# A change to a kernel

A Trainium2 kernel in raw Bass. Each change is traced through the code before it is run; then its result is given, and at the end why.

## The inputs

From the reference program:

~~~python
D_MODEL = 2048
BATCH = 1
SEQ = 256
DEPTH = 1
DEC_BATCH = 8
DEC_SEQ = 1
PAST_LEN = 2048
PAGE_SIZE = 128
NSA_HEADS = 16
NSA_KV_HEADS = 2
NSA_GROUP = NSA_HEADS // NSA_KV_HEADS
NSA_DH = 64
CMP_BLOCK = 32
CMP_STRIDE = 16
CMP_SPAN = CMP_BLOCK // CMP_STRIDE
CMP_HIDDEN = 64
SEL_BLOCK = 64
SEL_TOPK = 16
SEL_FORCE = 1.0e6
NSA_WINDOW = 512
DIL_PAIRS = ((128, 1), (512, 4), (2048, 16))
DIL_GROUPS = len(DIL_PAIRS)
DIL_HPG = 4
DIL_HEADS = DIL_GROUPS * DIL_HPG
DIL_DH = 128
ROPE_THETA = 500000.0
ROPE_FRACTION = 4
RMS_EPS = 1e-6
D_FF = ((8 * D_MODEL + 3 * 256 - 1) // (3 * 256)) * 256
Q_BLOCK = 128
NEG_INF = -1e30
NSA_Q_W = NSA_HEADS * NSA_DH
NSA_KV_W = 3 * 2 * NSA_KV_HEADS * NSA_DH
NSA_GATE_W = 3 * NSA_HEADS
DIL_QKV_W = 3 * DIL_HEADS * DIL_DH
MERGE_W = 2 * D_MODEL
PROJ_W = NSA_Q_W + NSA_KV_W + NSA_GATE_W + DIL_QKV_W + MERGE_W
DIL_OUT_W = DIL_HPG * DIL_DH
kernel_name = 'adaln_nsa_dilated_parallel_decoder_step'
~~~

The reference program's inputs, by name, type and shape:

~~~text
x_prompt: float32 [1, 256, 2048]
x_sample: float32 [8, 1, 2048]
cache_cmp_kv: float32 [1, 160, 128, 2, 2, 64]
cache_sel_kv: float32 [1, 160, 128, 2, 2, 64]
cache_win_kv: float32 [1, 8, 512, 2, 2, 64]
cache_dil1_kv: float32 [1, 8, 128, 2, 4, 128]
cache_dil2_kv: float32 [1, 8, 512, 2, 4, 128]
cache_dil3_kv: float32 [1, 8, 2048, 2, 4, 128]
page_table: int32 [8, 16]
c_prompt: float32 [1, 2048]
c_sample: float32 [8, 2048]
w_ada: float32 [1, 2048, 12288]
b_ada: float32 [1, 12288]
norm1_g: float32 [1, 2048]
w_in: float32 [1, 2048, 10544]
cmp_w1: float32 [1, 2, 32, 64, 64]
cmp_w2: float32 [1, 2, 64, 64]
cmp_pe: float32 [1, 2, 32, 64]
w_br_nsa: float32 [1, 1024, 2048]
w_br_dil: float32 [1, 512, 2048]
w_out: float32 [1, 2048, 2048]
norm2_g: float32 [1, 2048]
w_gate: float32 [1, 2048, 5632]
w_up: float32 [1, 2048, 5632]
w_down: float32 [1, 5632, 2048]
normf_g: float32 [2048]
~~~

## The kernel

This version passes the check below. Parts that the changes do not touch are left out, as marked.

~~~python
from contextlib import ExitStack
import numpy as np
import concourse.bass as bass
import concourse.mybir as mybir
from concourse.alu_op_type import AluOpType as ALU
F32 = mybir.dt.float32
F32R = mybir.dt.float32r
I32 = mybir.dt.int32
U32 = mybir.dt.uint32
ACT = mybir.ActivationFunctionType
AX = mybir.AxisListType
P = 128
# ... lines 13 to 37 left out
CW = 256
# ... lines 39 to 45 left out
for _n, _w in (("ident", P), ("ones", P), ("part8", 8), ("cos_nsa", T), ("sin_nsa", T),
# ... lines 47 to 55 left out
def constants():
# ... lines 57 to 61 left out
    put("ident", np.eye(P))
# ... lines 63 to 78 left out
    add = [np.where(m, 0.0, NEG) for m in ok]
# ... lines 80 to 89 left out
    b2, j8 = row[:32] // 16, np.arange(B)
    newmask = [np.where(j8[None, :] == 2 * bp + b2[:, None], 0.0, NEG) for bp in range(4)]
# ... lines 92 to 115 left out
class Signal:
    def __init__(self, sem, seen):
        self.sem, self.seen, self.marks, self.n = sem, seen, {}, 0
    def mark(self, *key, by=1):
        self.n += by
        if key:
            assert key not in self.marks, key
            self.marks[key] = self.n
        return self.sem, by
    def at(self, *key):
        if self.seen is None:
            return self.sem, 1
        return self.sem, self.seen[key]
    def last(self):
        return self.sem, self.n
INS = {"x_prompt": (1, TP, D), "x_sample": (B, 1, D), "cache_cmp_kv": (1, 160, PAGE, 2, KVH, DH),
       "cache_sel_kv": (1, 160, PAGE, 2, KVH, DH), "cache_win_kv": (1, B, WIN, 2, KVH, DH),
# ... lines 133 to 146 left out
def program(nc, i_, o_, ctx, seen):
# ... lines 148 to 150 left out
    def signal(name):
        signals[name] = Signal(sem(name), None if seen is None else seen[name])
        return signals[name]
    WORDS = 53192
    mem_at = -(-nc.sbuf_base // 32) * 32
    mem = ctx.enter_context(nc.sbuf_tensor("mem", [P, WORDS], F32))
# ... lines 157 to 162 left out
    def part(words, at=None):
# ... lines 164 to 174 left out
    ident, ones = const("ident"), const("ones")
# ... lines 176 to 242 left out
    def at(a, words):
        return mem[:, a:a + words]
# ... lines 245 to 248 left out
    c_sample = at(z_tmv.take(CONST["before"][0] - CONST_P), CONST["before"][0] - CONST_P)
    qb = at(z_tmv.take(B * 32), B * 32).rearrange("p (b r) -> p b r", r=32)
    qz = at(z_tmv.take(DHEADS * 64), DHEADS * 64).rearrange("p (j x) -> p j x", x=64)
    dqnew = at(z_tmv.take(96), 96).rearrange("p (j b) -> p j b", b=B)
    dknew = at(z_tmv.take(96), 96).rearrange("p (j b) -> p j b", b=B)
    knew = at(z_tmv.take(16), 16).rearrange("p (j b) -> p j b", b=B)
    pcmp, ptc = at(z_tmv.take(P), P), at(z_tmv.take(P), P)
    imp = at(z_tmv.take(4 * NSEL), 4 * NSEL)
    ranks = at(z_tmv.take(4 * NSEL), 4 * NSEL).rearrange("p (j i) -> p j i", i=NSEL)
    selx = at(z_tmv.take(P), P).rearrange("p (c j) -> p c j", c=4)
    am = at(z_tmv.take(P), P).rearrange("p (c j) -> p c j", c=4)
    gx = at(z_tmv.take(192), 192)
    gate12 = at(z_tmv.take(12), 12).rearrange("p (c r) -> p c r", r=3)
    stat_m, stat_d = (at(z_tmv.take(8), 8).rearrange("p (c r) -> p c r", r=2) for n in range(2))
    stat_n = at(z_tmv.take(2), 2)
    dstat = at(z_tmv.take(8), 8)
    st_m, st_w = (at(z_tmv.take(32), 32) for n in range(2))
    first = z_dqk.a
# ... lines 267 to 273 stand in the diff
    PTs = [at(z_const.take(PTW), PTW) for n in range(2)]
    Sw = at(z_at.take(256), 256).rearrange("p (c u r h) -> p c u r h", c=4, u=2, r=2)
    oR = at(z_at.take(2048), 2048).rearrange("p (c u r f) -> p c u r f", c=4, u=2, r=2)
    st_e = at(z_const.take(P), P)
    KSB = [z_tmp.take(512) for n in range(2)] + [z_tmn.take(512) for n in range(3)] + [z_dqk2.take(512) for n in range(2)]
    kcS, vcS = (at(CMP0 + n * B * P, B * P).rearrange("p (b n) -> p b n", n=P) for n in range(2))
    Ed, PTd = S[0][:, 0:408], PTs[0][:, 0:6 * P]
    oRd = [at(KSB[2], 1024).rearrange("p (b f) -> p b f", f=P), at(KSB[0], P)]
    USES = 16
    def g_slot(w):
        return (slot3, ring0, ring0 + SLOT, ring0 + 2 * SLOT, xT0)[w % 5]
    def page(b):
        return at(g_slot(b), SLOT).rearrange("p (t f) -> p t f", f=CW)
# ... lines 287 to 292 stand in the diff
    xs8 = gT[:, 0:B].unsqueeze(1)
    mT = mem[:, region:region + KT * T].rearrange("p (j t) -> p j t", t=T)
    fT = mem[:, region:region + FT * T].rearrange("p (j t) -> p j t", t=T)
    fourth = region + FT * T
    assert fourth + SLOT <= WORDS
    spare = fourth + SLOT
    dead_consts = CONST["cos_nsa"][0]
    def tiles_at(*runs):
        return [a + j * T for a, n in runs for j in range(n)]
    ffn_high = [spare + 2048, spare + 4096 + 4 * T, spare, dead_consts]
    h_high = tiles_at((oN0, 12), (spare + 4096, 4))
    siluP = part(KT * 32).rearrange("p (k c) -> p k c", c=32)
    ADA_PARTS, ADA_K = 6, 2
    ADA_STEPS = KT // ADA_K
    NA = ADA_PARTS * ADA_STEPS
    ADA_FIRST, ADA_LAST = 2, 3
    NA1, NA2 = ADA_FIRST * ADA_STEPS, ADA_LAST * ADA_STEPS
    X_OF_STEP = [a * 5 // 4 for a in range(NA1)]
# ... lines 311 to 354 left out
    kv_kept = nc.dram_tensor("kv_kept", (P, 2 * B * P), F32, kind="Internal").ap()
    x_kept = nc.dram_tensor("x_kept", (P, KT * T), F32, kind="Internal").ap()
    x_all = mem[:, xT0:xT0 + KT * T]
    pages = ctx.enter_context(nc.sbuf_tensor("pages", [P, B], I32))
    runs = ctx.enter_context(nc.sbuf_tensor("runs", [P, B], U32))
    bank = [ctx.enter_context(nc.psum_tensor(f"bank{n}", [P, 512], F32)) for n in range(8)]
    const_loaded = sem("const_loaded")
    pe_, act_, dve_ = signal("pe_step"), signal("act_step"), signal("dve_step")
    outs_stored = signal("outs_stored")
    stage_stored = [signal(f"stage{s}_stored") for s in range(2)]
    cmp_stored, rows_stored = signal("cmp_stored"), signal("rows_stored")
    sample_const, order_loaded = sem("sample_const"), sem("order_of_blocks_loaded")
    slot_in = [signal(f"sample_slot{s}_in") for s in range(5)]
    slot_pages = [signal(f"sample_slot{s}_pages_in") for s in range(5)]
    const_rest, c_loaded, x_loaded, vec_loaded = sem("const_rest"), sem("c_loaded"), sem("x_loaded"), sem("vec_loaded")
    pages_loaded = sem("pages_loaded")
    cmp_loaded = sem("compression_weights_loaded")
    x_stored, x_back = sem("x_stored"), sem("x_back")
# ... lines 373 to 379 stand in the diff
    mg_sig, mg_kept = sem("merge_sigmoids"), sem("merge_kept")
    mg_t = sem("merge_products")
    wo_high, wo_low, wo_half = sem("wout_high_parts"), sem("wout_low_parts"), sem("wout_halves_used")
    wo_t, wo_kept = sem("wout_products"), sem("wout_kept")
    ff_silu, ff_kept = sem("ffn_silu"), sem("ffn_kept")
    ff_high, ff_low, ff_half = sem("ffn_high_parts"), sem("ffn_low_parts"), sem("ffn_halves_used")
    nf_sq, nf_sum, nf_total = sem("last_norm_squares"), sem("last_norm_summed"), sem("last_norm_total")
    dn_high, dn_low, dn_half = sem("down_high_parts"), sem("down_low_parts"), sem("down_halves_used")
    dn_t, dn_kept = sem("down_products"), sem("down_kept")
    w_ld = {ph: [sem(f"{ph}_loaded{s}") for s in range(4)] for ph in ("merge", "wout", "ffn", "down")}
    w_ada, w_in, w_out = i_["w_ada"][0], i_["w_in"][0], i_["w_out"][0]
    w_gate, w_up, w_down = i_["w_gate"][0], i_["w_up"][0], i_["w_down"][0]
    w_bn, w_bd = i_["w_br_nsa"][0], i_["w_br_dil"][0]
    def rows(w, c, n=CW):
        return w[:, c].rearrange("(k p) n -> p k n", p=P)
    def head_rows(kv, c):
        return w_bn[kv * G * DH:(kv + 1) * G * DH, c].rearrange("(k d) n -> d k n", d=DH)
    CHUNKS = [(C_GATE, 48)] + [(C_KV + P * j, P) for j in range(6)] + [(P * j, P) for j in range(8)] \
# ... lines 398 to 417 left out
    UNITS = [("d", qt, h) for h in range(HG) for qt in range(QT)] + [("n", qt, g) for g in range(G) for qt in range(QT)]
    ND = HG * QT
    NU = len(UNITS)
# ... lines 421 to 423 left out
    TURN_AT = {10: ADA_LAST, 21: ADA_LAST + 1, NU + 1: ADA_LAST + 2}
    assert NF == 3 * ADA_STEPS and max(PART_END) == NU - 2
# ... lines 426 to 435 left out
    def _(sp):
        sp.dma_start(c_rows[0:1, :], i_["c_prompt"]).then_inc(c_loaded, 16)
        sp.dma_start(c_rows[1:1 + B, :], i_["c_sample"]).then_inc(c_loaded, 16)
        sp.dma_start(c_all[:, 0:CONST_A], i_["const"][:, 0:CONST_A]).then_inc(const_loaded, 16)
        sp.dma_start(x_tm, i_["x_prompt"][0].rearrange("(q p) f -> p q f", p=P)).then_inc(x_loaded, 16)
        sp.dma_start(x_ts[0:B, :], i_["x_sample"].rearrange("b o f -> (b o) f")).then_inc(x_loaded, 16)
        def ada_load(a):
            part_, step = a // ADA_STEPS, a % ADA_STEPS
            sp.dma_start(ada_block(a),
                         w_ada[step * ADA_K * P:(step + 1) * ADA_K * P, part_ * D:(part_ + 1) * D].rearrange("(k p) n -> p k n", p=P))\
                .then_inc(*ada_in[ada_slot(a)].mark("w", a, by=16))
        for a in range(NA1):
            if a == 3:
                sp.dma_start(c_all[:, CONST_A:CONST_P], i_["const"][:, CONST_A:CONST_P]).then_inc(const_rest, 16)
# ... lines 450 to 452 left out
        for c, (col, n) in enumerate(CHUNKS):
# ... lines 454 to 457 left out
            sp.dma_start(chunk_piece(chunk_low(c), c, F32), rows(w_in, slice(col, col + n))).then_inc(*proj_in[c % 4].mark("proj", c, by=16))
# ... lines 459 to 471 left out
        for a in range(NA2 + 1, NA2 + 4):
            sp.wait_ge(*pe_.at("acc", NT - 2 if a == NA2 + 1 else NT - 1))
            ada_load(a)
        for a in range(NA2 + 4, NA):
            sp.wait_ge(*pe_.at("ada", a - 4))
            ada_load(a)
            if a == NA2 + 13:
                sp.wait_ge(*dve_.at("sample_q"))
                before_at = CONST["before"][0]
                sp.dma_start(c_sample, i_["const"][:, CONST_P:before_at]).then_inc(sample_const, 16)
                sp.dma_start(before_c, i_["const"][:, before_at:CONST_W]).then_inc(order_loaded, 16)
        def dil_load(w):
            kv, q = (w - 8) // 4, w % 4
            sp.wait_ge(*pe_.at("used", w - 5))
            for b in (2 * q, 2 * q + 1):
                for g, (_, d) in enumerate(DIL):
                    src = i_[f"cache_dil{g + 1}_kv"][0, b].rearrange("(n r) s h d -> n r s (h d)", r=d)[:, 0, kv]
# ... lines 489 to 497 stand in the diff
            dil_load(w)
        def merge_load(s, col):
            if s < 2:
                sp.dma_start(slot(s), rows(w_in, bass.ds(col, CW))).then_inc(w_ld["merge"][s], 16)
            else:
                for kv in range(KVH):
                    sp.dma_start(slot(2)[kv * DH:(kv + 1) * DH, 0:8, :], head_rows(kv, slice(0, CW))).then_inc(w_ld["merge"][2], 16)
                sp.dma_start(slot(2)[:, 8:12, :], rows(w_bd, slice(0, CW))).then_inc(w_ld["merge"][2], 16)
        for s in range(3):
            sp.wait_ge(*pe_.at("used", 11 + s))
            merge_load(s, (C_MERGE, C_MERGE + D, 0)[s])
        sp.wait_ge(*pe_.at("used", 14))
        sp.dma_start(x_all, x_kept).then_inc(x_back, 16)
        with sp.Fori(1, 8) as i:
            cols = [sp.snap(i * CW + C_MERGE), sp.snap(i * CW + (C_MERGE + D))]
            sp.wait_ge(mg_half, i * 6 - 4)
            merge_load(0, cols[0])
# ... lines 515 to 544 left out
        for k in range(0, KT, 4):
# ... lines 546 to 548 left out
            sp.dma_start(o_["y_prompt"][0].rearrange("(q p) f -> p q f", p=P)[:, :, cols], y_tm[:, :, cols])\
                .then_inc(*outs_stored.mark(by=16))
        sp.dma_start(o_["y_sample"].rearrange("b o f -> (b o) f"), y_ts[0:B, :]).then_inc(*outs_stored.mark("y", by=16))
# ... lines 552 to 557 left out
    def _(pool):
        def first_gathers():
            for u in range(B):
                if u:
                    pool.wait_ge(*pe_.at(*{1: ("siluT",), 2: ("xT", KT - 1)}.get(u, ("used0", u - 2))))
                src = i_["cache_cmp_kv"][0].rearrange("n (j t) s h d -> (n j) (t s h d)", j=8)
                pool.indirect_dma_start(first_page(u), None, src, bass.IndirectOffsetOnAxis(runs[:, u:u + 1], 0))\
                    .then_inc(*pages_in[u % 3].mark("use", u, by=16))
        def selected_gathers():
            for w in range(B):
                if w == 0:
                    pool.wait_ge(*dve_.at("sample_q"))
                elif w < 5:
# ... lines 571 to 573 left out
                src = i_["cache_sel_kv"][0].rearrange("n (j t) s h d -> (n j) (t s h d)", j=8)
                pool.indirect_dma_start(at(g_slot(w), SLOT), None, src, bass.IndirectOffsetOnAxis(runs[:, w:w + 1], 0))\
                    .then_inc(*slot_pages[w % 5].mark("use", w, by=16))
        def copies(name, n, c, parts=1):
            src, dst = i_[f"cache_{name}_kv"][0], o_[f"s_{name}"][0]
# ... lines 579 to 586 left out
        for c in range(B):
            for z, a in copies("dil2", 512, c):
                pool.wait_ge(mg_half, 1 + 6 * c)
                pool.dma_start(z, a).then_inc(*caches_copied.mark(by=16))
        for c in range(B):
            pool.wait_ge(wo_half, 1 + 2 * c)
            for name, n in (("dil1", 128), ("win", WIN)):
                for z, a in copies(name, n, c):
                    pool.dma_start(z, a).then_inc(*caches_copied.mark(by=16))
        for c in range(B):
            for eighth, (z, a) in enumerate(copies("dil3", 2048, c, 8)):
# ... lines 598 to 602 left out
                pool.dma_start(z, a).then_inc(*caches_copied.mark(*(("all",) if (c, eighth) == (B - 1, 7) else ()), by=16))
    @block.tensor
    def _(pe):
        mm, turn = nc.tensor.matmul, nc.tensor.transpose
        pe.wait_ge(const_loaded, 16)
        pe.wait_ge(c_loaded, 2 * 16)
        for k in range(KT):
            last = turn(bank[0][:, 9 * k:9 * k + 9], c_rows[0:9, k * P:(k + 1) * P], ident[0:9, 0:9])
        last.then_inc(*pe_.mark("siluT"))
        pe.wait_ge(x_loaded, 2 * 16)
        for k in range(KT):
# ... lines 614 to 616 left out
            for q in range(QT):
                turn(z[:, q * P:(q + 1) * P], x_tm[:, q, k * P:(k + 1) * P], ident)
            turn(z[:, TP:T], x_ts[0:B, k * P:(k + 1) * P], ident[0:B, 0:B]).then_inc(*pe_.mark("xT", k))
        pe.wait_ge(vec_loaded, 4 * 16)
        turn(bank[1][:, 0:96], vec_rows[0:96, 0, :], ident[0:96, 0:96])
        turn(bank[1][:, 96:144], vec_rows[0:48, 1, :], ident[0:48, 0:48]).then_inc(*pe_.mark("vecT"))
# ... lines 623 to 636 left out
        def ada(a):
# ... lines 638 to 640 left out
            elif step == 0 and part_ not in (0, ADA_LAST):
# ... lines 642 to 649 left out
        def ada_turn(part_):
# ... lines 651 to 653 left out
            for f in range(4):
                last = turn(ada_banks(part_)[1][:, f * P:(f + 1) * P], ada_row(part_)[:, f * P:(f + 1) * P], ident)
            last.then_inc(*pe_.mark("ada_turn", part_))
        NX = 4 * B
        def sample_compress(x):
            if x < NX:
                b, kv, eighth = x // 4, x % 4 // 2, x % 2
                if x % 4 == 0:
                    pe.wait_ge(*pages_in[b % 3].at("use", b))
                page = first_page(b).rearrange("p (t f) -> p t f", f=CW)
                for half, e in enumerate((act_, dve_)):
                    if x >= 2:
                        pe.wait_ge(*e.at("cx", x - 2))
                    for t in range(4):
                        last = turn(bank[4 + 2 * (x % 2) + half][:, t * P:(t + 1) * P],
                                    page[:, 8 * eighth + 4 * half + t, kv * P:(kv + 1) * P], ident)
# ... lines 670 to 702 left out
        def token_major(n):
# ... lines 704 to 708 left out
            for q in range(QT):
                turn(bank[6 + n % 2][:, q * P:(q + 1) * P], source(n)[:, q * P:(q + 1) * P], ident)
            turn(bank[6 + n % 2][0:B, TP:TP + P], source(n)[:, TP:T], ident).then_inc(*pe_.mark("tm", n))
        for n in range(NT + 2):
# ... lines 713 to 755 left out
            if n == 1:
                pe.wait_ge(*act_.at("raw", 0))
                for q in range(QT):
                    turn(bank[6][:, q * 48:(q + 1) * 48], tmp[0:48, 0, q * P:(q + 1) * P], ident[0:48, 0:48])
                turn(bank[6][0:B, 128:176], tmp[0:48, 0, TP:T], ident[0:48, 0:48]).then_inc(*pe_.mark("gateT"))
# ... lines 761 to 785 left out
        def probs(u):
# ... lines 787 to 789 left out
            for n, (c, _) in enumerate(blocks(u)):
                last = turn(bank[2 + n // 4][:, (n % 4) * P:(n % 4 + 1) * P], E[:, u % 2, c:c + P], ident)
# ... lines 792 to 819 left out
        def cmp_turns(qt):
            pe.wait_ge(*(act_.at("cmp_pt", 0) if qt else dve_.at("cmp_p")))
            for g in range(G):
                last = mm(bank[7][g % 2 * DH:g % 2 * DH + 2 * NBP, g // 2 * P:(g // 2 + 1) * P],
                          cmp_p[:, qt, 2 * g:2 * g + 2, :].rearrange("p x n -> p (x n)"), ident, start=True, stop=True)
# ... lines 825 to 828 left out
        for u in range(NU + 2):
            if u < NU:
# ... lines 831 to 841 left out
            if 1 <= u <= NU:
# ... lines 843 to 845 left out
            if u in TURN_AT:
                if TURN_AT[u] == ADA_LAST + 1:
                    pe.wait_ge(*dve_.at("am"))
                    pe.wait_ge(*act_.at("cpt"))
                ada_turn(TURN_AT[u])
            if u == 14:
# ... lines 852 to 855 left out
                for b2 in range(2):
                    for c in range(4):
                        mm(bank[7][32 * c:32 * c + 32, 0:NBS], qb[:, 2 * c + b2, :], kcS[:, 2 * c + b2, 0:NBS],
                           start=(b2 == 0), stop=(b2 == 1))
                pe.wait_ge(*dve_.at("gx"))
                mm(bank[7][:, P:P + 192], const("rowsel2")[0:B, :], gx[0:B, :], start=True, stop=True).then_inc(*pe_.mark("cs"))
            if u == 16:
                pe.wait_ge(*dve_.at("cp"))
                mm(bank[7][0:H, 0:NBS], const("group"), pcmp[:, 0:NBS], start=True, stop=True).then_inc(*pe_.mark("imp"))
            if u == 17:
                pe.wait_ge(*dve_.at("cpg"))
                turn(bank[7][0:NBS, P:2 * P], pcmp[:, 0:NBS], ident).then_inc(*pe_.mark("cpt"))
            if u == 19:
                pe.wait_ge(*dve_.at("sel"))
                pe.wait_ge(*act_.at("cpt"))
                mm(bank[7][:, 2 * P:3 * P], const("spread")[0:H, :], selx[0:H].rearrange("p c j -> p (c j)"), start=True, stop=True)\
                    .then_inc(*pe_.mark("spread"))
        def copier(y):
            return (act_, dve_)[y % 5 % 2]
        def turn_keys(b):
            for i in range(5):
                y = 5 * b + i
# ... lines 878 to 897 stand in the diff
            for g in range(4):
                mm(bank[2][32 * g:32 * g + 32, 0:P], qb[:, b, :], key_buffer(5 * b + 4)[:, g * P:(g + 1) * P],
                   start=(b2 == 0), stop=(b2 == 1 and g > 0))
            mm(bank[2][0:32, P:P + 2 * B], qb[:, b, :], knew.rearrange("p j b -> p (j b)"), start=False, stop=(b2 == 1))\
                .then_inc(*pe_.mark("ks", b))
        def pair_probs(c):
            pe.wait_ge(*act_.at("se", c))
            if c:
                pe.wait_ge(*act_.at("pt", "s", c - 1))
                pe.wait_ge(*dve_.at("pt", "s", c - 1))
            for t in range(4):
                last = turn(bank[6][:, t * P:(t + 1) * P], S[c % 2][:, t * P:(t + 1) * P], ident)
            last.then_inc(*pe_.mark("spt", c))
            turn(bank[3][:, 0:P], S[c % 2][:, 528:656], ident)
            for r in range(2):
                last = turn(bank[3][0:B, (1 + r) * P:(2 + r) * P], S[c % 2][:, 512 + r * B:520 + r * B], ident)
            last.then_inc(*pe_.mark("spw", c))
        def pair_values(c):
            pe.wait_ge(*act_.at("pt", "s", c))
            pe.wait_ge(*dve_.at("pt", "s", c))
# ... lines 918 to 929 stand in the diff
                              start=False, stop=True)
                last.then_inc(*pe_.mark("used", b))
                pe_.marks["win_used", b] = pe_.n
        NZ = NG * B
        def dil_keys(z):
            b, g = z // NG, z % NG
            w = 8 + b // 2
# ... lines 937 to 954 stand in the diff
                          key_buffer(40 + z)[:, h * P:(h + 1) * P], start=(z == 0), stop=(z == NZ - 1))
            last.then_inc(*pe_.mark("sz", z))
        def dil_steps(z0, z1):
            for z in range(z0, z1):
                dil_keys(z)
                if z:
                    dil_scores(z - 1)
        pe.wait_ge(*act_.at("o", NU - 1))
        pe.wait_ge(*dve_.at("max", NU - 1))
        pe.wait_ge(*dve_.at("mod", ADA_PARTS - 1))
        for b in range(B):
            turn_keys(b)
            if b % 2 == 0 and b:
                pair_probs(b // 2 - 1)
            key_scores(b)
            if b % 2 == 0 and b:
                pair_values(b // 2 - 1)
# ... lines 972 to 974 left out
        turn(bank[2][0:8, 0:P], stat_m.rearrange("p c r -> p (c r)"), ident)
        turn(bank[2][0:8, P:2 * P], stat_d.rearrange("p c r -> p (c r)"), ident).then_inc(*pe_.mark("stats"))
# ... lines 977 to 980 left out
        turn(bank[2][:, 2 * P:2 * P + 8], st_e[0:8, :], ident[0:8, 0:8]).then_inc(*pe_.mark("weights"))
# ... lines 982 to 997 left out
        for g in range(NG):
            last = turn(bank[6][:, g * P:(g + 1) * P], Ed[:, g * P:(g + 1) * P], ident)
        last.then_inc(*pe_.mark("dpt", 0))
        for g in range(NG):
            last = turn(bank[3][0:B, g * P:(g + 1) * P], Ed[:, 384 + g * B:384 + (g + 1) * B], ident)
        last.then_inc(*pe_.mark("dpt", 1))
        pe.wait_ge(*act_.at("PTd"))
        for b in range(B):
            w = 12 + b // 2
            if b % 2 == 0:
                pe.wait_ge(*slot_in[w % 5].at("use", w))
            for g in range(NG):
                for h in range(HG):
                    last = mm(bank[1 + b // 4][32 * h:32 * h + 32, b % 4 * P:(b % 4 + 1) * P], PTd[:, g * P + 32 * h:g * P + 32 * h + 32],
                              dil_rows(1, b, g)[:, h * P:(h + 1) * P], start=(g == 0), stop=(g == NG - 1))
# ... lines 1013 to 1021 left out
        heads = ident.rearrange("p (h r) -> p r h", r=RD)
# ... lines 1023 to 1040 left out
        def merge(i, first):
            for s in range(3):
                for f in range(2):
# ... lines 1044 to 1049 left out
                    elif not first and f == 0:
# ... lines 1051 to 1066 left out
        for i in range(2):
            for s in range(4):
                for f in range(2):
# ... lines 1070 to 1073 left out
                    elif n == 2:
# ... lines 1075 to 1129 left out
        for k in range(KT):
# ... lines 1131 to 1134 left out
            for q in range(QT):
                turn(z[:, q * P:(q + 1) * P], hT[:, k, q * P:(q + 1) * P], ident)
            turn(z[0:B, TP:TP + P], hT[:, k, TP:T], ident).then_inc(*pe_.mark("y", k))
# ... lines 1138 to 1147 left out
    def _(act):
        A, cp = nc.scalar.activation, nc.scalar.copy
        act.dma_start(pages[:], i_["pages"]).then_inc(pages_loaded, 16)
        act.dma_start(vec_rows[0:96, 0, :], i_["b_ada"][0].rearrange("(j f) -> j f", f=P)).then_inc(vec_loaded, 16)
        for n, v in enumerate((i_["norm1_g"][0], i_["norm2_g"][0], i_["normf_g"])):
            act.dma_start(vec_rows[KT * n:KT * (n + 1), 1, :], v.rearrange("(j f) -> j f", f=P)).then_inc(vec_loaded, 16)
        act.dma_start(cmp_all, i_["cmp_all"]).then_inc(cmp_loaded, 16)
        act.wait_ge(*pe_.at("siluT"))
        A(c_sig, bank[0][:, 0:KT * 9], ACT.Sigmoid).then_inc(*act_.mark("sig"))
        for k in range(KT + 1):
            if k < KT and k % 2 == 0:
                act.wait_ge(*pe_.at("xT", k))
                cp(xT[:, k, :], bank[2 + k % 4][:, 0:T]).then_inc(*act_.mark("xT", k))
# ... lines 1161 to 1165 left out
        def ada_out(part_):
# ... lines 1167 to 1169 left out
            cp(ada_row(part_), ada_banks(part_)[0][:, :]).then_inc(*act_.mark("ada_row", part_))
# ... lines 1171 to 1173 left out
        cp(peb[0:64, :], bank[1][0:64, 0:2]).then_inc(*act_.mark("peb"))
        def weights_high(n):
# ... lines 1176 to 1180 left out
            cp(chunk_piece(chunk_high(n), n, F32R), chunk_piece(chunk_low(n), n, F32)).then_inc(*act_.mark("w_high", n))
        NX = 4 * B
        for x in range(NX + 3):
# ... lines 1184 to 1188 left out
            if x < NX:
                act.wait_ge(*pe_.at("cx", x, 0))
                for h, l in PARTS:
                    cp(pair_columns(x, 0, h, l), turned_tokens(x, 0, h, l)).then_inc(*act_.mark(*(("cx", x) if (h, l) == (1, 1) else ())))
            for k in norm_tiles(x):
                act.wait_ge(*act_.at("h", "n1", k))
                cp(half_tile(n1_high[k]), hT[:, k, :]).then_inc(*act_.mark("n1_high", k))
            if x in (NX - 3, NX - 2):
                weights_high(x - NX + 3)
            if x >= 4 and x % 4 == 0:
                b = x // 4 - 1
                act.wait_ge(*pe_.at("hid", b))
                cp(cbsh[0:64].rearrange("p (j n) -> p j n", j=4)[:, :, 0:NBS],
# ... lines 1202 to 1205 left out
            if x >= 5 and x % 4 == 1:
                b = x // 4 - 1
                act.wait_ge(*pe_.at("kvc", b))
                cp(kcS0[:, b, 0:NBS], bank[2][:, 0:NBS]).then_inc(*act_.mark())
                cp(vcS0[0:NBS, b, :], bank[2][0:NBS, P:2 * P]).then_inc(*act_.mark("kvc", b))
# ... lines 1211 to 1225 left out
        def tm(n):
# ... lines 1227 to 1234 left out
            elif kind == "dv":
# ... lines 1236 to 1241 left out
            cp(dst, zq).then_inc(*act_.mark())
            cp(tmS[0:B, row, :], z[0:B, TP:TP + P]).then_inc(*act_.mark("tm", n))
            if kind == "dk" and j % 2:
# ... lines 1245 to 1247 left out
                if g == 0:
                    act.dma_start(o[:, 0, hh:hh + 2, :].rearrange("t h d -> t (h d)"), stage[:, u, 1, :])\
                        .then_inc(*stage_stored[u].mark(by=16))
                else:
                    act.dma_start(o[:, 0, hh:hh + 2, :].rearrange("(q p) h d -> p q (h d)", p=P), stage[:, u, :, :])\
                        .then_inc(*stage_stored[u].mark(*(("last",) if j >= DHEADS - 4 else ()), by=16))
            if kind == "v":
                act.wait_ge(*act_.last())
                name = ("cmp", "sel", "win")[j]
                act.dma_start(o_["p_" + name][0, 0].rearrange("(q p) s h d -> p q (s h d)", p=P),
                              tmN[:, :, 2 * j:2 * j + 2, :].rearrange("p q j f -> p q (j f)"))\
                    .then_inc(*(cmp_stored.mark("p_cmp", by=16) if j == 0 else rows_stored.mark(by=16)))
                dst = o_["s_" + name][0, :, 0] if j < 2 else o_["s_win"][0, :, WIN - 1]
                act.dma_start(dst.rearrange("b s h d -> b (s h d)"),
                              tmS[0:B, 2 * j:2 * j + 2, :].rearrange("p j f -> p (j f)")).then_inc(*rows_stored.mark(by=16))
            if kind == "dv" and j % HG == HG - 1:
# ... lines 1264 to 1266 left out
                if g == 0:
                    act.dma_start(o.rearrange("t h d -> t (h d)"), tmV[:, 1, 0:HG, :].rearrange("p j f -> p (j f)"))\
                        .then_inc(*rows_stored.mark(by=16))
                else:
                    act.dma_start(o.rearrange("(q p) h d -> p q (h d)", p=P),
                                  tmV[:, :, g * HG:(g + 1) * HG, :].rearrange("p q j f -> p q (j f)"))\
                        .then_inc(*rows_stored.mark(by=16))
                for kv in range(2):
                    r = 6 + kv * DHEADS + g * HG
                    act.dma_start(o_[f"s_dil{g + 1}"][0, :, DIL[g][0] - 1, kv].rearrange("b h d -> b (h d)"),
                                  tmS[0:B, r:r + HG, :].rearrange("p j f -> p (j f)"))\
                        .then_inc(*rows_stored.mark(*(("all",) if (g, kv) == (NG - 1, 1) else ()), by=16))
        for n in range(NT + 2):
            if n < NT:
# ... lines 1281 to 1283 left out
                if n >= 3:
# ... lines 1285 to 1287 left out
                    elif kind in ("v", "dv"):
# ... lines 1289 to 1294 left out
                cp(tmp[0:m, n % 3, :], bank[acc_bank(n)][0:m, 0:T]).then_inc(*act_.mark("raw", n))
# ... lines 1296 to 1302 left out
            if n == 13:
                act.wait_ge(*pe_.at("hid", "p"))
                cp(pbsh[0:64, :, 0:NBP], bank[6][64:128, 0:64].rearrange("p (j n) -> p j n", j=4)[:, :, 1:NBP + 1])\
# ... lines 1306 to 1312 left out
            if n == 16:
                act.wait_ge(*pe_.at("kvc", "p"))
                cp(kcP[:, 0:NBP], bank[7][:, 0:NBP]).then_inc(*act_.mark("kvc", "p"))
# ... lines 1316 to 1322 left out
        def pt_copy(u):
# ... lines 1324 to 1327 left out
            for c in range(0, tiles_, 4):
                w = min(4, tiles_ - c) * P
                cp(PT[c // 4][:, 0:w], bank[2 + c // 4][:, 0:w]).then_inc(*act_.mark(*(("pt", u) if c + 4 >= tiles_ else ())))
        def o_copy(u):
# ... lines 1332 to 1334 left out
            cp((oN if kind == "n" else oD)[:, h, qt * P:(qt + 1) * P], z[:, 0:P]).then_inc(*act_.mark("o", u))
        for u in range(NU + 2):
            if u - 1 in PART_END:
                ada_out(PART_END[u - 1])
            if u < NU:
# ... lines 1340 to 1354 left out
            if 1 <= u <= NU:
                pt_copy(u - 1)
            if u >= 2:
                o_copy(u - 2)
            if u == 1:
                act.wait_ge(*dve_.at("cmp_m"))
                A(cmp_p, cmp_p, ACT.Exp, scale=SC_N).then_inc(*act_.mark("cmp_e"))
            if u in (3, 4):
                act.wait_ge(*pe_.at("cmp_t", u - 3))
                for base in (0, DH):
                    r = slice(base, base + 2 * NBP)
                    cp(cmp_pt[r, u - 3, :], bank[7][r, :]).then_inc(*act_.mark(*(("cmp_pt", u - 3) if base else ())))
            if u == 15:
                act.wait_ge(*dve_.at("cm"))
                A(pcmp[:, 0:NBS], bank[7][:, 0:NBS], ACT.Exp, bias=stat_n[:, 1:2], scale=SC_N,
                  accum_out=dstat[:, 0:1]).then_inc(*act_.mark("ce"))
            if u == 17:
                act.wait_ge(*pe_.at("cpt"))
                cp(ptc[0:NBS, :], bank[7][0:NBS, P:2 * P]).then_inc(*act_.mark("cpt"))
        def keys_copy(b, i):
            y = 5 * b + i
# ... lines 1376 to 1382 stand in the diff
              accum_out=stat_d[:, c, 0:1]).then_inc(*act_.mark())
            A(S[c % 2][:, 520:656], S[c % 2][:, 520:656], ACT.Exp, bias=stat_n[:, 1:2], scale=SC_N,
              accum_out=stat_d[:, c, 1:2]).then_inc(*act_.mark("se", c))
        def probs_copy(c):
            act.wait_ge(*pe_.at("spt", c))
            if c >= 2:
                act.wait_ge(*pe_.at("used", 2 * c - 3))
            cp(PTs[c % 2][:, 0:4 * P], bank[6][:, :]).then_inc(*act_.mark("pt", "s", c))
        def values_copy(c):
            act.wait_ge(*pe_.at("used", 2 * c + 1))
            cp(oR[:, c].rearrange("p u r f -> p (u r f)"), bank[7][:, :]).then_inc(*act_.mark("oR", c))
# ... lines 1394 to 1400 stand in the diff
            keys_copy(b, 2)
            if b % 2 == 0 and b:
                exponentials(b // 2 - 1)
            keys_copy(b, 4)
            if b % 2 == 0 and b:
                probs_copy(b // 2 - 1)
                values_copy(b // 2 - 1)
        for z in range(0, NG * B, 2):
            if z == 4:
                exponentials(3)
            if z == 6:
                probs_copy(3)
            if z == 10:
                values_copy(3)
            if z == 12:
                act.wait_ge(*dve_.at("stats"))
                A(st_e[0:8, :], st_e[0:8, :], ACT.Exp, scale=SC_N).then_inc(*act_.mark("weights"))
            dil_copy(z)
# ... lines 1419 to 1422 left out
        for kv in range(2):
            r = slice(kv * DH, (kv + 1) * DH)
            cp(oN[r, :, TP:T], bank[7][r, 0:P].rearrange("p (b h) -> p h b", b=B)[:, kv * G:(kv + 1) * G, :])\
                .then_inc(*act_.mark(*(("oN",) if kv else ())))
        act.wait_ge(*pe_.at("dpt", 0))
        cp(PTd[:, 0:3 * P], bank[6][:, 0:3 * P]).then_inc(*act_.mark("PTd"))
        def high(a, buffer, f, k_tiles, done):
            raw = piece(a, SLOT, F32)[:, 0:k_tiles * CW].rearrange("p (k n) -> p k n", n=CW)[:, :, f * P:(f + 1) * P]
            cp(half_chunk(buffer, k_tiles), raw).then_inc(done, 1)
        xs = [hT[:, k, :] for k in range(KT)] + [oN[:, k, :] for k in range(8)] + [oD[:, k, :] for k in range(4)]
        sig = tmp
        def inputs_high(tiles_):
            for k in tiles_:
                cp(half_tile(x_high[k]), xs[k]).then_inc(*act_.mark("x_high", k))
# ... lines 1437 to 1440 left out
        cp(oRd[0][:, 0:4, :].rearrange("p b f -> p (b f)"), bank[1][:, :]).then_inc(*act_.mark())
        inputs_high(range(8, KT))
        act.wait_ge(*pe_.at("pvN"))
        cp(oRd[1], bank[3][:, 3 * P:4 * P]).then_inc(*act_.mark("oRd"))
        high(slot_at(0), merge_high[1], 1, KT, mg_high)
        act.wait_ge(*pe_.at("oTd"))
        cp(oD[:, :, TP:T], bank[7][:, 0:RD].rearrange("p (b h) -> p h b", b=B)).then_inc(*act_.mark("oD"))
# ... lines 1448 to 1477 left out
        for n in range(16):
# ... lines 1479 to 1483 left out
            elif n:
                act.wait_ge(mg_half, 45 + n)
            high(slot_at(s), wout_high[n % 4], f, KT, wo_high)
            if n < 2:
                if n == 0:
                    act.wait_ge(mg_half, 46)
                for k in (range(KT - 2), range(KT - 2, KT))[n]:
                    act.wait_ge(mg_kept, k + 1)
                    cp(half_tile(x_high[k]), mT[:, k, :]).then_inc(*act_.mark("m_high", k))
# ... lines 1493 to 1523 left out
        def hidden_high(s, tiles_):
            for k in tiles_:
                cp(half_tile(f_high[s * KD + k]), fT[:, s * KD + k, :]).then_inc(*act_.mark(f"f_high{s}", k))
# ... lines 1527 to 1551 left out
        for k in range(0, KT, 2):
            act.wait_ge(*pe_.at("y", k))
            z = bank[k % 8]
            cp(y_tm[:, :, k * P:(k + 1) * P], z[:, 0:TP].rearrange("p (q f) -> p q f", q=QT)).then_inc(*act_.mark())
            cp(y_ts[0:B, k * P:(k + 1) * P], z[0:B, TP:TP + P]).then_inc(*act_.mark("y", k))
    @block.vector
    def _(dve):
# ... lines 1559 to 1571 left out
        for k in range(KT + 3):
# ... lines 1573 to 1579 left out
            elif k > 4:
# ... lines 1581 to 1647 left out
        def norm(tag, g, shift):
# ... lines 1649 to 1651 left out
            elif tag == "n2":
# ... lines 1653 to 1737 left out
        def select(u):
# ... lines 1739 to 1741 left out
            if u == 9:
# ... lines 1743 to 1745 left out
                v.memset(qb, 0.0).then_inc(*dve_.mark())
# ... lines 1747 to 1752 left out
                for kv in range(2):
                    r = slice(kv * DH, (kv + 1) * DH)
                    for b2 in range(2):
                        v.tensor_copy(qb[r, b2:B:2, 16 * b2 + G * kv:16 * b2 + G * kv + G],
                                      qK[r, :, TP + b2:T:2].rearrange("p g b -> p b g")).then_inc(*dve_.mark())
# ... lines 1758 to 1770 left out
            if u == 15:
# ... lines 1772 to 1774 left out
                v.tensor_scalar(pcmp[:, 0:NBS], pcmp[:, 0:NBS], dstat[:, 0:1], None, ALU.mult).then_inc(*dve_.mark("cp"))
# ... lines 1776 to 1788 left out
                link(v.tensor_tensor(rk[0:H], rk[0:H], const("before")[0:H].rearrange("p (j i) -> p j i", i=NSEL), ALU.mult))
# ... lines 1790 to 1797 left out
            if u == 19:
                dve.wait_ge(*pe_.at("spread"))
                v.tensor_scalar(am, bank[7][:, 2 * P:3 * P].rearrange("p (c j) -> p c j", c=4), -1.0, -NEG, ALU.add, ALU.mult)\
                    .then_inc(*dve_.mark("am"))
# ... lines 1802 to 1826 left out
        for u in range(NU):
# ... lines 1828 to 1838 left out
            if kind == "n":
                mask = const("causal")[:, 0:P] if qt == 0 else const("causal")[:, P:3 * P]
                for kv in range(KVH):
                    for x in (2 * kv, 2 * kv + 1):
                        v.tensor_tensor_reduce(e[:, x * W:(x + 1) * W], bank[kv][:, x % 2 * W:(x % 2 + 1) * W], mask, 1.0, -3e38,
# ... lines 1844 to 1857 left out
            else:
                mask = const("dilmask")[:, 0:3 * P] if qt == 0 else const("dilmask")[:, 3 * P:9 * P]
                v.tensor_tensor_reduce(e[:, 0:2 * W], bank[0][:, 0:2 * W], mask[:, 0:2 * W], 1.0, -3e38, ALU.add, ALU.max,
                                       mx[:, 0:1]).then_inc(*dve_.mark())
                v.tensor_tensor_reduce(e[:, 2 * W:3 * W], bank[1][:, 0:W], mask[:, 2 * W:3 * W], 1.0, -3e38, ALU.add, ALU.max,
                                       mx[:, 1:2]).then_inc(*dve_.mark("max", u))
                dve.wait_ge(*dve_.last())
                link(v.tensor_tensor(mx[:, 0:1], mx[:, 0:1], mx[:, 1:2], ALU.max))
                v.tensor_scalar(nm[:, 0:1], mx[:, 0:1], -SC_D, None, ALU.mult).then_inc(*dve_.mark("nm", u, 0))
                whole(WHOLE[u:u + 1])
                dve.wait_ge(*act_.at("e", u, 0))
                link(v.reciprocal(den[:, 0:1], den[:, 0:1]))
                v.tensor_scalar(e[:, 0:3 * W], e[:, 0:3 * W], den[:, 0:1], None, ALU.mult).then_inc(*dve_.mark("p", u))
            if u - 1 in TURN_AT:
                ada_mod(TURN_AT[u - 1])
            if u < ND:
                compressed(u)
            select(u)
        ada_mod(ADA_PARTS - 1)
        def softmax(c):
            s_ = S[c % 2]
            dve.wait_ge(*pe_.at("ks", 2 * c + 1))
            if c >= 2:
                dve.wait_ge(*pe_.at("spw", c - 2))
            v.memset(s_[:, 512:528], NEG).then_inc(*dve_.mark())
# ... lines 1883 to 1889 stand in the diff
            dve.wait_ge(*dve_.last())
            v.tensor_reduce(stat_m[:, c, 0:1], s_[:, 0:520], AX.X, ALU.max).then_inc(*dve_.mark())
            link(v.tensor_reduce(stat_m[:, c, 1:2], s_[:, 520:656], AX.X, ALU.max))
            if c:
                dve.wait_ge(*act_.at("se", c - 1))
            v.tensor_scalar(stat_n, stat_m[:, c, :], -SC_N, None, ALU.mult).then_inc(*dve_.mark("snm", c))
        def keys_copy(b, i):
            y = 5 * b + i
# ... lines 1898 to 1904 stand in the diff
                dve.wait_ge(*pe_.at("used", 2 * c - 3))
            v.tensor_copy(PTs[c % 2][:, 4 * P:5 * P], bank[3][:, 0:P]).then_inc(*dve_.mark())
            v.tensor_copy(PTs[c % 2][0:B, 5 * P:7 * P], bank[3][0:B, P:3 * P]).then_inc(*dve_.mark("pt", "s", c))
# ... lines 1908 to 1914 stand in the diff
            keys_copy(b, 3)
            if b % 2 == 0 and b:
                probs_copy(b // 2 - 1)
            if b % 2:
                softmax(b // 2)
        for z in range(1, NG * B, 2):
            if z == 7:
                probs_copy(3)
                dve.wait_ge(*pe_.at("stats"))
                link(v.tensor_reduce(st_m[0:8, :], bank[2][0:8, 0:P].rearrange("p (g c) -> p c g", g=4), AX.X, ALU.max))
                v.tensor_tensor(st_e[0:8].rearrange("p (g c) -> p g c", g=4), bank[2][0:8, 0:P].rearrange("p (g c) -> p g c", g=4),
                                st_m[0:8].unsqueeze(1).broadcast_to([8, 4, 32]), ALU.subtract).then_inc(*dve_.mark("stats"))
            if z == 13:
                dve.wait_ge(*act_.at("weights"))
                part_sums = S[1][0:8, 0:P]
                link(v.tensor_tensor(part_sums, st_e[0:8, :], bank[2][0:8, P:2 * P], ALU.mult))
                link(v.tensor_reduce(st_w[0:8, :], part_sums.rearrange("p (g c) -> p c g", g=4), AX.X, ALU.add))
                link(v.reciprocal(st_w[0:8, :], st_w[0:8, :]))
# ... lines 1933 to 2116 left out
        def down(i, u, before, kept_before=True, very_first=False):
# ... lines 2118 to 2143 left out
def kernel(**inputs):
# ... lines 2145 to 2147 left out
    for _ in range(2):
# ... lines 2149 to 2151 left out
        ins["const"] = nc.dram_tensor("in_const", (P, CONST_W), F32, kind="ExternalInput").ap()
# ... lines 2153 to 2163 left out
~~~

## The check

Each version is built for the chip and then run in the instruction-level simulator with its race detector on. The run must end, and the outputs must be finite and agree with the reference within bounds. A version can fail by a data race, a semaphore race, a deadlock, NaN or inf, wrong values, a read of memory that it has not written, or a refusal by the build. The simulator fills memory that was never written with NaN and refuses most reads of bytes that still belong to an earlier tile.

## Change 1, to the kernel above

~~~diff
--- before.py
+++ after.py
@@ -267,7 +267,8 @@
     before_c, rk = at(z_dqk.take(NSEL * NSEL), NSEL * NSEL), at(z_dqk.take(NSEL * NSEL), NSEL * NSEL).rearrange("p (j i) -> p j i", i=NSEL)
     z_dqk2 = Zone(first, z_dqk.end - first)
     win_at = [z_dqk2.take(1024), z_qk.take(1024), z_qk.take(1024)]
-    win = [at(a, 1024).rearrange("p (t f) -> p t f", t=4) for a in win_at]
+    win_k = [at(a, 512).rearrange("p (t f) -> p t f", t=4) for a in (win_at[0] + 512, win_at[2] + 512)]
+    win_v = [at(a, 512).rearrange("p (t f) -> p t f", t=4) for a in (win_at[0], win_at[1], win_at[1] + 512, win_at[2])]
     SW = 656
     S = [at(z_qk.take(SW), SW), at(z_const.take(SW), SW)]
     PTW = 4 * P + P + 2 * P
@@ -287,6 +288,10 @@
     def dil_rows(kv, b, g):
         a = g_slot(8 + 4 * kv + b // 2) + b % 2 * 1536 + g * 512
         return at(a, 512)
+    def key_bank(y):
+        return bank[(4, 5, 0)[y % 3]]
+    def dil_bank(z):
+        return bank[(5, 4, 1)[z % 3]]
     def key_buffer(y):
         return at(KSB[y % 7], 512)
     prod = mem[:, region + KT * T:region + (KT + 4) * T].rearrange("p (j t) -> p j t", t=T)
@@ -373,7 +378,8 @@
     kv_stored, kv_loaded = sem("compressed_kv_stored"), sem("compressed_kv_loaded")
     proj_in = [signal(f"projection_weights{s}_in") for s in range(4)]
     pages_in = [signal(f"pages{s}_in") for s in range(3)]
-    win_in = [signal(f"window{s}_in") for s in range(3)]
+    win_k_in = [signal(f"window_keys{s}_in") for s in range(2)]
+    win_v_in = [signal(f"window_values{s}_in") for s in range(4)]
     caches_copied = signal("caches_copied")
     ada_in = [signal(f"ada_weights{s}_in") for s in range(4)]
     mg_high, mg_low, mg_half = sem("merge_high_parts"), sem("merge_low_parts"), sem("merge_halves_used")
@@ -489,9 +495,12 @@
                     sp.dma_start(dil_rows(kv, b, g), src)\
                         .then_inc(*slot_in[w % 5].mark(*(("use", w) if (b % 2, g) == (1, NG - 1) else ()), by=16))
         for b in range(B):
-            sp.wait_ge(*(dve_.at("am") if b == 0 else pe_.at("s", NU - 1) if b < 3 else pe_.at("win_used", b - 3)))
-            sp.dma_start(win[b % 3], i_["cache_win_kv"][0, b].rearrange("(p t) s h d -> p t (s h d)", t=4))\
-                .then_inc(*win_in[b % 3].mark("use", b, by=16))
+            rows_of_window = i_["cache_win_kv"][0, b].rearrange("(p t) s h d -> p t s (h d)", t=4)
+            sp.wait_ge(*(dve_.at("am") if b == 0 else pe_.at("s", NU - 1) if b == 1 else pe_.at("ky", 5 * b - 6)))
+            sp.dma_start(win_k[b % 2], rows_of_window[:, :, 0, :]).then_inc(*win_k_in[b % 2].mark("use", b, by=16))
+            if b >= 4:
+                sp.wait_ge(*pe_.at("win_used", b - 4))
+            sp.dma_start(win_v[b % 4], rows_of_window[:, :, 1, :]).then_inc(*win_v_in[b % 4].mark("use", b, by=16))
             if b >= 6:
                 dil_load(b + 2)
         for w in range(B + 2, USES):
@@ -878,20 +887,20 @@
                 if i == 0:
                     pe.wait_ge(*slot_pages[b % 5].at("use", b))
                 if i == 4:
-                    pe.wait_ge(*win_in[b % 3].at("use", b))
-                if y >= 2:
-                    pe.wait_ge(*copier(y - 2).at("ky", y - 2))
+                    pe.wait_ge(*win_k_in[b % 2].at("use", b))
+                if y >= 3:
+                    pe.wait_ge(*copier(y - 3).at("ky", y - 3))
                 for t in range(4):
-                    last = turn(bank[4 + y % 2][:, t * P:(t + 1) * P],
-                                page(b)[:, 4 * i + t, 0:P] if i < 4 else win[b % 3][:, t, 0:P], ident)
+                    last = turn(key_bank(y)[:, t * P:(t + 1) * P],
+                                page(b)[:, 4 * i + t, 0:P] if i < 4 else win_k[b % 2][:, t, :], ident)
                 last.then_inc(*pe_.mark("ky", y))
         def key_scores(b):
             c, b2 = b // 2, b % 2
-            if b2 == 0 and c >= 2:
-                pe.wait_ge(*dve_.at("smask", c - 2))
+            if b2 == 0 and c:
+                pe.wait_ge(*dve_.at("smask", c - 1))
             pe.wait_ge(*dve_.at("ky", 5 * b + 3))
             for g in range(4):
-                mm(bank[c % 2][32 * g:32 * g + 32, :], qb[:, b, :], key_buffer(5 * b + g), start=(b2 == 0), stop=(b2 == 1))
+                mm(bank[1][32 * g:32 * g + 32, :], qb[:, b, :], key_buffer(5 * b + g), start=(b2 == 0), stop=(b2 == 1))
             if b2 == 0 and c:
                 pe.wait_ge(*dve_.at("swin", c - 1))
             pe.wait_ge(*act_.at("ky", 5 * b + 4))
@@ -918,12 +927,13 @@
             if c:
                 pe.wait_ge(*act_.at("oR", c - 1))
             for b in (2 * c, 2 * c + 1):
+                pe.wait_ge(*win_v_in[b % 4].at("use", b))
                 for r in range(2):
                     z = (b % 2 * 2 + r) * P
                     probs_ = PTs[c % 2][:, r * 4 * P:(4 - 3 * r) * P + r * 4 * P]
                     for t in range(4 if r == 0 else 1):
                         for g in range(4):
-                            values = page(b)[:, 4 * g + t, P:2 * P] if r == 0 else win[b % 3][:, g, P:2 * P]
+                            values = page(b)[:, 4 * g + t, P:2 * P] if r == 0 else win_v[b % 4][:, g, :]
                             mm(bank[7][32 * g:32 * g + 32, z:z + P], probs_[:, t * P + 32 * g:t * P + 32 * g + 32], values,
                                start=(t == 0), stop=(g > 0 and t == 3 - 3 * r))
                     last = mm(bank[7][0:32, z:z + P], PTs[c % 2][0:B, (5 + r) * P:(5 + r) * P + 32], tmS[0:B, 2 * (r + 1) + 1, :],
@@ -937,18 +947,20 @@
             if g == 0 and b % 2 == 0:
                 pe.wait_ge(*slot_in[w % 5].at("use", w))
             if z < 2:
-                pe.wait_ge(*copier(38 + z).at("ky", 38 + z))
+                pe.wait_ge(*copier(37 + 2 * z).at("ky", 37 + 2 * z))
+            elif z == 2:
+                pe.wait_ge(*dve_.at("smask", 3))
             else:
-                pe.wait_ge(*(act_, dve_)[z % 2].at("kz", z - 2))
+                pe.wait_ge(*(act_, dve_)[(z - 3) % 2].at("kz", z - 3))
             for h in range(HG):
-                last = turn(bank[4 + z % 2][:, h * P:(h + 1) * P], dil_rows(0, b, g)[:, h * P:(h + 1) * P], ident)
+                last = turn(dil_bank(z)[:, h * P:(h + 1) * P], dil_rows(0, b, g)[:, h * P:(h + 1) * P], ident)
             last.then_inc(*pe_.mark("kz", z))
             if g == NG - 1 and b % 2:
                 pe_.marks["used", w] = pe_.n
         def dil_scores(z):
             b, g = z // NG, z % NG
             if z == 0:
-                pe.wait_ge(*dve_.at("smask", 2))
+                pe.wait_ge(*copier(38).at("ky", 38))
             pe.wait_ge(*(act_, dve_)[z % 2].at("kz", z))
             for h in range(HG):
                 last = mm(bank[0][32 * h:32 * h + B, g * P:(g + 1) * P], qz[:, g * HG + h, 8 * b:8 * b + 8],
@@ -1376,7 +1388,7 @@
             act.wait_ge(*pe_.at("ky", y))
             if y >= 7:
                 act.wait_ge(*pe_.at("ks", (y - 7) // 5))
-            cp(key_buffer(y), bank[4 + y % 2][:, :]).then_inc(*act_.mark("ky", y))
+            cp(key_buffer(y), key_bank(y)[:, :]).then_inc(*act_.mark("ky", y))
         def exponentials(c):
             act.wait_ge(*dve_.at("snm", c))
             A(S[c % 2][:, 0:520], S[c % 2][:, 0:520], ACT.Exp, bias=stat_n[:, 0:1], scale=SC_N,
@@ -1394,7 +1406,7 @@
         def dil_copy(z):
             act.wait_ge(*pe_.at("kz", z))
             act.wait_ge(*(pe_.at("ks", B - 1) if z < 7 else pe_.at("sz", z - 7)))
-            cp(key_buffer(40 + z), bank[4 + z % 2][:, :]).then_inc(*act_.mark("kz", z))
+            cp(key_buffer(40 + z), dil_bank(z)[:, :]).then_inc(*act_.mark("kz", z))
         act.wait_ge(*pe_.at("pv", NU - 1))
         for b in range(B):
             keys_copy(b, 0)
@@ -1883,7 +1895,7 @@
             mask = am[:, c, :].unsqueeze(1).unsqueeze(3).broadcast_to([P, 4, 32, 4])
             dve.wait_ge(*dve_.last())
             v.tensor_tensor(s_[:, 0:512].rearrange("p (t j k) -> p t j k", t=4, k=4),
-                            bank[c % 2][:, :].rearrange("p (t j k) -> p t j k", t=4, k=4), mask, ALU.add).then_inc(*dve_.mark("smask", c))
+                            bank[1][:, :].rearrange("p (t j k) -> p t j k", t=4, k=4), mask, ALU.add).then_inc(*dve_.mark("smask", c))
             v.tensor_tensor(s_[0:32, 512:528], bank[2][0:32, P:P + 2 * B], const("newmask")[0:32, 16 * c:16 * c + 16], ALU.add)\
                 .then_inc(*dve_.mark())
             v.tensor_copy(s_[:, 528:656], bank[2][:, 0:P]).then_inc(*dve_.mark("swin", c))
@@ -1898,7 +1910,7 @@
             dve.wait_ge(*pe_.at("ky", y))
             if y >= 7:
                 dve.wait_ge(*pe_.at("ks", (y - 7) // 5))
-            v.tensor_copy(key_buffer(y), bank[4 + y % 2][:, :]).then_inc(*dve_.mark("ky", y))
+            v.tensor_copy(key_buffer(y), key_bank(y)[:, :]).then_inc(*dve_.mark("ky", y))
         def probs_copy(c):
             dve.wait_ge(*pe_.at("spw", c))
             if c >= 2:
@@ -1908,7 +1920,7 @@
         def dil_copy(z):
             dve.wait_ge(*pe_.at("kz", z))
             dve.wait_ge(*(pe_.at("ks", B - 1) if z < 7 else pe_.at("sz", z - 7)))
-            v.tensor_copy(key_buffer(40 + z), bank[4 + z % 2][:, :]).then_inc(*dve_.mark("kz", z))
+            v.tensor_copy(key_buffer(40 + z), dil_bank(z)[:, :]).then_inc(*dve_.mark("kz", z))
         dve.wait_ge(*pe_.at("pv", NU - 1))
         for b in range(B):
             keys_copy(b, 1)
~~~

### Trace

1. The hunks in order.
 - Zones: three `win` buffers of 1024 words become two `win_k` and four `win_v` of 512 words.
 - `key_bank(y)` = banks 4, 5, 0 by y%3; `dil_bank(z)` = banks 5, 4, 1 by z%3.
 - Signals: `win_in` (3) becomes `win_k_in` (2) and `win_v_in` (4).
 - SP: two window DMAs per b, with new waits.
 - PE `turn_keys`: bank from `key_bank`, wait on the copier of y-3 instead of y-2, source `win_k`.
 - PE `key_scores`: always bank 1, wait on `smask` c-1.
 - PE `pair_values`: waits `win_v_in`, reads `win_v`.
 - PE `dil_keys`/`dil_scores`: new banks and first-trip waits.
 - ACT and DVE `keys_copy`, `dil_copy`, and DVE `softmax`: banks follow.

2. Window zones. `win_k` takes win_at[0]+512 and win_at[2]+512. `win_v` takes win_at[0], win_at[1], win_at[1]+512, win_at[2]. These are six halves of the same 3072 words, with no overlap and no growth. Both of b=0's halves lie in win_at[0], guarded by `dve_.at("am")` as before. For b=1 they are win_at[2]+512 and win_at[1], behind `pe_.at("s", NU - 1)`. b=2 and b=3 fill win_at[1]+512 and win_at[2], issued by SP after that same wait. Closed.

3. Window DMA shape. `"(p t) s h d -> p t s (h d)"` with t=4 gives [128, 4, 2, 128]; index 0 gives K as [128, 4, 128], matching `win_k[b % 2]`, and index 1 gives V. The old columns 0:P and P:2P were the same split. The partition is dim 0 of the SBUF side. Legal.

4. Reuse of the window slots. K for b=2 waits PE `ky` 5·2-6 = 4, the turn of b=0's window; b=7 waits 29, which is b=5. V for b=4 waits `win_used` 0, and for b=7 `win_used` 3. Each semaphore has one DMA in flight: PE waited for `win_k_in[0]` use 0 before `ky` 4, which releases the next. The full 16 per DMA is waited on, as the Trainium skill's DMA page requires for data to have landed. No semaphore race.

5. Can SP block? b=6: K waits `ky` 24, made in `turn_keys(4)`, whose K load is already issued. V waits `win_used` 2, from `pair_values(1)` in PE trip 4; it needs V 2 and 3, issued earlier. b=7: `ky` 29 is trip 5, `win_used` 3 is trip 4. `dil_load(9)` waits `used` 4, from `pair_values(2)` in trip 6, needing V 4, 5 and K 6, all issued. No cycle.

6. Key banks. y=0,1,2,3 use banks 4,5,0,4. The write at y=3 waits `copier(0).at("ky", 0)`, the reader of bank 4. At y=20 (bank 0) the wait is on copier(17), bank 0. At y=39 (bank 4) it is on copier(36), bank 4. First use of bank 0 at y=2 follows PE's `dve_.at("max", NU - 1)`. The bank rotation itself is guarded.

7. Every wait on `copier(y - 2)` was removed, so who else leaned on it? `key_scores(b)` reads `key_buffer(5 * b + g)` for g=0..3. The copiers, by `(act_, dve_)[y % 5 % 2]`, are ACT for 5b, DVE for 5b+1, ACT for 5b+2, DVE for 5b+3. In front of the four matmuls stands `pe.wait_ge(*dve_.at("ky", 5 * b + 3))` and, for even b from 2 on, `smask` c-1. `act_.at("ky", 5 * b + 4)` comes only after the four matmuls. So ACT's copies need an earlier wait.

8. Trip b=0 by hand, before the change: y=4 waited copier(2) = ACT `ky` 2, so g=2 was covered. After the change: y=3 waits ACT `ky` 0, y=4 waits DVE `ky` 1, then `win_k_in`, then DVE `ky` 3. Nothing on PE waits for ACT `ky` 2. The matmul g=2 reads `key_buffer(2)`, which ACT writes by `cp(key_buffer(y), key_bank(y)[:, :])` with y=2.

9. Is it ordered indirectly? DVE's copy of y=3 waits `pe_.at("ky", 3)` and, only for y>=7, a `ks`; neither is an ACT increment. PE's `ky` 3 waited only ACT `ky` 0. The window DMA for b=0 waited `am`, set before this loop. ACT and DVE are separate engines, so DVE finishing y=3 says nothing of ACT having finished y=2. The read of `key_buffer(2)` by PE is unordered with ACT's write.

10. Other trips. For b=2, 4, 6 `pair_probs` runs between `turn_keys(b)` and `key_scores(b)` and waits `act_.at("se", c)`, which ACT issues after `keys_copy(b, 2)` on the same counter; that closes g=2 there. For b=1: y=9 waits copier(6) = DVE, and `pair_probs` is skipped. ACT's copy of y=7 is again waited on by nobody before g=2. The same holds for b=3, 5, 7. So five of eight trips lack the edge.

11. The key buffer's reuse: the copy of y waits `ks` (y-7)//5, which covers the previous reader; unchanged. Also unaffected: g=0, since y=5b+3 waits ACT `ky` 5b.

12. Scores in bank 1. `key_scores` for c=1 starts after `smask` 0, the DVE read of bank 1, and DVE reaches `softmax(0)` in trip b=1 after `ks` 1. No cycle: PE trip 2 has turned keys 10 to 14 by then. Closed.

13. Dilated part. z=0 bank 5: last key there is y=37, waited. z=1 bank 4: y=39, waited. z=2 bank 1: `smask` 3, issued by DVE before its dilated loop. z=3 waits kz 0, bank 5. `dil_scores(0)` writes bank 0 after copier(38), the last reader there. Each `dil_scores` waits `kz` z for its own buffer. Closed.

14. Weighing. The one fault found is the missing order between ACT's copy of key 5b+2 and the PE matmul g=2, first at b=0. The edge is absent on every schedule, so a race detector can meet it whatever the timing; wrong scores would be a later effect. The forecast is a data race on `key_buffer(2)`.

Verdict before the run: it fails with a data race (chance of passing: 4 in 100).

### Result

The version failed with a data race.

~~~text
RaceCondition: Single-core race (core 0)
READ(mem) without proper synchronization with prior op WRITE(mem) which is Activation instruction #564, but this READ is only synchronized with Activation instructions through #563.
Prior Instruction I-10835 : ACT TensorCopy wait:S[pe_step]>=329 out=[dt.float32@mem_set+38680:[[53192, 128], [1, 512]]] in=[dt.float32@bank0_set:[[512, 128], [1, 512]]]  update:S[act_step]++1
Current Instruction I-5251 :  PE Matmult out=[dt.float32@bank1_set+32768:[[512, 32], [1, 512]]] in=[dt.float32@mem_set+38680:[[53192, 128], [1, 512]], dt.float32@mem_set+40666:[[53192, 128], [1, 32]]] start_tensor_calc=True stop_tensor_calc=False tile_size=(128, 32) tile_position=(0, 64) 
~~~

## Trying a fix

Steps 8 and 9 found it: the PE Matmult at bank1 position (0, 64) is `g=2`, reading `mem_set+38680`, which ACT #564 writes; PE is synchronized only through #563. The ACT 5b+2 edge must precede these matmuls in `key_scores`, covering step 10's trips too.

~~~diff
--- before.py
+++ after.py
@@ -899,4 +899,5 @@
             if b2 == 0 and c:
                 pe.wait_ge(*dve_.at("smask", c - 1))
+            pe.wait_ge(*act_.at("ky", 5 * b + 2))
             pe.wait_ge(*dve_.at("ky", 5 * b + 3))
             for g in range(4):
~~~

Every trip now waits for ACT's copy of key 5b+2 before the first score matmul, while the DVE wait covers the odd keys. ACT needs only PE `ky` 5b+2 and an earlier `ks`, all issued before this wait, so no cycle appears. No signal, space or count is added. The remaining risk is a fault the first one hid, in left-out dilated or merge lines that use banks 1, 4 or 5; the printed waits look complete. Chance of passing: 90 in 100.

The patched version passed the check.

The pass confirms that the added ACT wait restores the missing edge and closes no cycle. It cures the fault; the patched version was not run on a chip. For b=0, 1, 3, 5, 7 the matmuls for g=0 and g=1 now also wait for ACT's copy of key 5b+2, which they do not read; a wait just before g=2 would leave them free of it. For b=2, 4, 6 the wait in `pair_probs` already stood before all four. "odd keys" is false for odd b: DVE copies 5b+1 and 5b+3. "needs only" omits the waits in front of ACT's earlier instructions.

## Why change 1 failed

The overview page of the Trainium skill gives the deciding rule: engines run in parallel and synchronize only through semaphores. Before the change, the bank-reuse wait `copier(y - 2)` at y=5b+4 was ACT's `ky` 5b+2, so it ordered the data as well. A chip would be exposed too: PE could read old bytes of `key_buffer(2)`. The failing version was not run there.

The trace in hindsight. The forecast was right, in the kind of failure and in the buffer. Steps 7 to 9 decided it, and step 10's count holds: the wait in `pair_probs` leaves b=0, 1, 3, 5, 7 open. Step 8 lists the waits of y=4 in the wrong order: the code waits `win_k_in` first and DVE `ky` 1 after it, but nothing turns on that order. The pass of the patched version settles, for the simulator, the doubts about window slots, the SP waits, bank 1 and the dilated banks.

To carry over. When a bank-reuse wait is loosened, as here from y-2 to y-3, check that every later reader of the copied buffers is still ordered after the copy, by a wait of its own, by an earlier wait on the same engine or through other waits, since the old wait may have been ordering the data as well as the bank.
